# A change to a kernel

A Trainium2 kernel in raw Bass. Each change is traced through the code before it is run; then its result is given, and at the end why.

## The inputs

From the reference program:

~~~python
D_MODEL = 1024
BATCH = 1
SEQ = 512
DEPTH = 1
N_MEM = 256
D_MIX = D_MODEL
D_MLSTM = D_MIX // 2
N_MLSTM_HEADS = 4
MLSTM_HEAD_DIM = D_MLSTM // N_MLSTM_HEADS
MLSTM_CHUNK = 128
CONV_WIDTH = 5
D_GMLP = D_MIX - D_MLSTM
N_GMLP_GROUPS = 4
GMLP_GROUP_DIM = D_GMLP // N_GMLP_GROUPS
GMLP_CHUNK = 128
N_GATES = 4 * N_MLSTM_HEADS
PROJ_COLS = 4 * D_MLSTM + N_GATES + 2 * D_GMLP
N_XATTN_HEADS = 4
XATTN_HEAD_DIM = D_MODEL // N_XATTN_HEADS
N_EXPERT_GROUPS = 4
EXPERTS_PER_GROUP = 8
N_EXPERTS = N_EXPERT_GROUPS * EXPERTS_PER_GROUP
TOP_K_IN_GROUP = 2
D_EXPERT = D_MODEL // 2
MOE_BLOCK = 128
RMS_EPS = 1e-6
LN_EPS = 1e-5
NEG_INIT = -1e30
DEPTH_2 = 2
N_BRANCH = 4
BRANCH_WIDTH = 256
HEAD_DIM = 64
N_HEADS = BRANCH_WIDTH // HEAD_DIM
MLA_Q_RANK = 256
MLA_KV_RANK = 128
MLA_NOPE_DIM = 64
MLA_ROPE_DIM = 32
MLA_V_DIM = BRANCH_WIDTH // N_HEADS
ROPE_BASE = 10000.0
CONV_CH = BRANCH_WIDTH
CONV_WIDTH_2 = 31
FORGET_BIAS_INIT = 3.0
Q_BLOCK = 128
N_GROUPS = 4
TOP_K = 2
def setup_inputs(seed=0):
    out = dict(first_inputs(seed))
    for name, value in second_inputs(seed + 1).items():
        if name != "x":
            out[name + "_2"] = value
    return out
def setup_inputs(seed=0):
    import zlib
    import numpy as np
    out = dict(_drawn_inputs(seed))
    spreads = {}
    factors = {'conv_b': 4.621,
     'ln_v_b': 3.822,
     'b_rg': 3.634,
     'b_re': 4.284,
     'b_gate_2': 8.0,
     'b_forget_2': 64.0,
     'mla_q_norm_2': 8.0,
     'mla_kv_norm_2': 8.0,
     'conv_b_2': 5.443,
     'conv_ln_g_2': 8.0,
     'conv_ln_b_2': 7.07,
     'b_router_group_2': 6.294,
     'b_router_expert_2': 5.291}
    for name, (base, spread) in spreads.items():
        noise = np.random.default_rng([zlib.crc32(name.encode()), seed]).standard_normal(out[name].shape)
        drawn = base * np.exp(spread * noise) if base else spread * noise
        out[name] = jnp.asarray(drawn.astype(out[name].dtype))
    for name, factor in factors.items():
        out[name] = (out[name] * factor).astype(out[name].dtype)
    return out
~~~

## The kernel

This version passes the check below. Parts that the changes do not touch are left out, as marked.

~~~python
from contextlib import ExitStack
import numpy as np
import concourse.bass as bass
from concourse import mybir
from concourse.alu_op_type import AluOpType as ALU
P = 128
F32 = mybir.dt.float32
F32R = mybir.dt.float32r
HI, LO = 0, 1
I32 = mybir.dt.int32
U32 = mybir.dt.uint32
ACT = mybir.ActivationFunctionType
# ... lines 13 to 15 left out
S = 512
DC = D // P
TT = S // P
NE = 32
NG = 4
EPG = NE // NG
SLOTS = 64
MAX_BLOCKS = NE + 2 * S // SLOTS
TABLE = MAX_BLOCKS + 5
# ... lines 25 to 30 left out
    def sb(self, name, shape, dtype=F32, side=None):
        return self.stack.enter_context(self.nc.sbuf_tensor(f"{self.name}_{name}", shape, dtype, side=side))
    def sem(self, name):
        handle = self.nc.alloc_semaphore(f"{self.name}_{name}")
        self.sems.append(handle)
        return handle
# ... lines 37 to 44 left out
        self.engine, self.semaphore, self.count = engine, semaphore, 0
# ... lines 46 to 51 left out
class Item:
    def __init__(self, chunk, operands, rows, n, engine, out):
        self.chunk, self.operands, self.rows, self.n, self.engine, self.out = chunk, operands, rows, n, engine, out
WIDTH = 256
FIRST = 4
def dense(nc, name, k, chunks, items, raw_ring=3, side=None, before=None, act_side=None, pe_side=None, banks=8,
# ... lines 58 to 63 left out
    for it in items:
# ... lines 65 to 68 left out
    with Stage(nc, name) as st:
# ... lines 70 to 89 left out
        with nc.Block() as block:
# ... lines 91 to 99 left out
            def _(pe):
                if before is not None:
                    before.pe(pe)
                for i, it in enumerate(items):
                    if i >= banks:
                        pe.wait_ge(emptied[items[i - banks].engine], nth[i - banks])
                    pairs = it.operands(w[:, it.chunk % 2])
                    if i > 0 or before is None:
                        wait_low(pe, it.chunk)
                    for j, (stationary, moving) in enumerate(pairs):
# ... lines 110 to 114 left out
                        last = nc.tensor.matmul(ps[0:it.rows, i % banks, 0:it.n], stationary, moving,
                                                start=j == 0, stop=j == len(pairs) - 1)
# ... lines 117 to 120 left out
            def _(act):
                def first_high(n):
                    if n == 0:
                        act.wait_ge(landed[0], 16)
                    span = slice(n * step, (n + 1) * step)
# ... lines 126 to 138 left out
                for c in range(len(chunks)):
                    if c + 1 < len(chunks):
                        high(c + 1)
                    for i, it in enumerate(items):
                        if it.chunk == c and it.engine == "act":
                            act.wait_ge(bank_full, i + 1)
                            it.out(nc.scalar, ps[0:it.rows, i % banks, 0:it.n]).then_inc(emptied["act"], 1)
# ... lines 146 to 150 left out
            def _(dve):
                def first_low(n):
                    dve.wait_ge(first_high_ready, n + 1)
                    span = slice(n * step, (n + 1) * step)
# ... lines 155 to 166 left out
                for c in range(len(chunks)):
                    if c + 1 < len(chunks):
                        low(c + 1)
                    for i, it in enumerate(items):
                        if it.chunk == c and it.engine == "dve":
                            dve.wait_ge(bank_full, i + 1)
                            it.out(nc.vector, ps[0:it.rows, i % banks, 0:it.n]).then_inc(emptied["dve"], 1)
# ... lines 174 to 177 left out
PARTS = ((HI, HI), (HI, LO), (LO, HI))
# ... lines 179 to 184 left out
class TurnSplit:
# ... lines 186 to 194 left out
    def pe(self, pe):
        for c in range(self.n):
            for t in range(self.tiles):
                last = self.nc.tensor.transpose(self.bank(c)[:, t * P:(t + 1) * P], self.src(t, c), self.k["ident"][:])
# ... lines 199 to 215 left out
        vec = self.nc.vector
# ... lines 217 to 266 left out
def plain(nc, out, gain=None):
    def f(eng, src):
        if eng is nc.scalar:
            return eng.activation(out, src, ACT.Identity, scale=1.0 if gain is None else gain)
        if gain is None:
            return eng.tensor_copy(out, src)
        return eng.tensor_scalar(out, src, gain, None, ALU.mult)
# ... lines 274 to 315 left out
        self.column, self.mask, self.row, self.shift, self.add = column, mask, row, shift, add
# ... lines 317 to 323 left out
def attention(nc, name, k, kind, units, query, key, value, out, dv, scale, branches=None):
    ps, ident, vec, sca = k["ps"], k["ident"], nc.vector, nc.scalar
    U = len(units)
    late = 1 if kind in ("stick", "mlstm") else 0
    with Stage(nc, name) as st:
# ... lines 329 to 354 left out
        def wait(eng, sem, value):
            if value > 0:
                eng.wait_ge(sem, value)
# ... lines 358 to 360 left out
        with nc.Block() as block:
# ... lines 362 to 366 left out
            def _(pe):
                for n in range(steps):
                    if n < U:
# ... lines 370 to 372 left out
                        pairs = list(zip(qs, ks)) if isinstance(qs, list) else [(qs, ks)]
                        for j, (q, kk) in enumerate(pairs):
                            last = nc.tensor.matmul(scores(n), q, kk, start=j == 0, stop=j == len(pairs) - 1)
# ... lines 376 to 379 left out
                    if 0 <= m < U:
# ... lines 381 to 383 left out
                        for c in range((u.hi - u.lo) // P):
                            last = nc.tensor.transpose(ps[:, 2 + m % 2, c * P:(c + 1) * P], pr[:, m % 2, c * P:(c + 1) * P],
                                                       ident[:])
# ... lines 387 to 441 left out
            def _(dve):
                link = Chain(dve, chain)
                for n in range(steps):
# ... lines 445 to 447 left out
                    if n < U:
                        u = units[n]
                        w_ = u.hi - u.lo
                        one = slice(n, n + 1)
# ... lines 452 to 494 left out
                    if 0 <= m < U:
                        u = units[m]
                        one = slice(m, m + 1)
# ... lines 498 to 514 left out
def constants(nc, st, ps):
    k = {"ps": ps}
    for n, shape, dt in (("ident", [P, P], F32), ("ones", [P, P], F32), ("before", [P, P], F32), ("upto", [P, P], F32),
                         ("after", [P, P], F32), ("mask_le", [P, 2 * S - P], F32), ("mask_lt", [P, 2 * S - P], F32),
                         ("iota_e", [P, NE], F32), ("group_of", [P, NE], F32), ("iota", [P, SLOTS], F32), ("choice", [P, 2, TT], F32), ("second", [P, 1], F32)):
        k[n] = st.sb(n, shape, dt)
    return k
def make_constants(nc, k, pool, made):
# ... lines 523 to 525 left out
    for n in ("ident", "mask_le", "mask_lt", "mask_ge"):
        g.memset(k[n][:], 0.0)
    g.memset(k["second"][:], -2.0)
    g.iota(k["iota_e"][:], [[1, NE]], 0, 0, allow_small_or_imprecise_dtypes=True)
# ... lines 530 to 535 left out
    g.affine_select(k["ident"][:], k["ident"][:], [[-1, P]], ALU.not_equal, 1.0, 0, 1)
# ... lines 537 to 543 left out
def start_up(nc, k, x, rows_of_x, h, columns, column_rows, loads, col):
    vec, sca = nc.vector, nc.scalar
    with Stage(nc, "up") as st:
# ... lines 547 to 553 left out
        with nc.Block() as block:
# ... lines 555 to 566 left out
            def _(dve):
                link = Chain(dve, chain)
                vec.memset(r[:, 4, :], 1.0).then_inc(cleared, 1)
                def squares(t):
                    at = slice(t, t + 1)
# ... lines 572 to 576 left out
                    link(vec.scalar_tensor_tensor(r[:, 3, at], mv[:, t, 0:1], mv[:, t, 0:1], mv[:, t, 1:2], ALU.mult, ALU.add))
                    vec.tensor_scalar(r[:, 0, at], r[:, 3, at], 1e-6, None, ALU.add).then_inc(mean_ready, 1)
# ... lines 579 to 601 left out
        self.st, self.w_gate_up, self.w_down, self.ff = st, w_gate_up, w_down, ff
# ... lines 603 to 628 left out
class Router:
    def __init__(self, st, w_rg, b_rg, w_re, b_re):
        self.w = st.sb("router", [P, DC, NG + NE])
        self.bias = st.sb("router_bias", [P, NG + NE])
        self.loads = [(self.w[:, :, 0:NG], w_rg.rearrange("(c p) n -> p c n", p=P)),
                      (self.w[:, :, NG:], w_re.rearrange("(c p) n -> p c n", p=P)),
                      (self.bias[:, 0:NG], b_rg.partition_broadcast(P)), (self.bias[:, NG:], b_re.partition_broadcast(P))]
def moe(nc, name, k, x, rows_dram, h_rows, gain, ring, router, norm, alpha=1.0):
    FF = ring.ff
    NF = FF // P
    RING = ring.n
    TURNS, TAIL = NE // RING, NE % RING
    HALF = FF // 2
    HF = HALF // P
    ident, ps = k["ident"], k["ps"]
    y_dram = nc.dram_tensor(f"{name}_dram_y", [4 * S, D // 2], F32).ap()
    spare_dram = nc.dram_tensor(f"{name}_dram_spare", [4, SLOTS], F32).ap()
    with Stage(nc, name) as st:
# ... lines 647 to 655 left out
        logits = st.sb("logits", [P, TT, NG + NE])
# ... lines 657 to 666 left out
        hot = st.sb("hot", [P, 2, TT, NE])
        both = st.sb("both", [P, TT, NE])
# ... lines 669 to 672 left out
        nblk = st.sb("nblk", [P, 3, NE])
        ends = st.sb("ends", [P, 3, NE])
        slot = st.sb("slot", [P, TT, NE])
        picked = st.sb("picked", [P, 2, TT, NE])
        slotf = st.sb("slotf", [P, 2 * TT])
        blk = st.sb("blk", [P, 3, 2 * TT])
# ... lines 679 to 685 stand in the diff
        choicecur = [st.sb(f"choicecur{n}", [P, 1], U32) for n in range(2)]
        tokcur = [st.sb(f"tokcur{n}", [SLOTS, 1], U32) for n in range(2)]
        aside = st.sb("aside", [1, 1])
        rows_stored = st.sem("rows_stored")
        chain = st.sem("dve_chain")
        diff_ready = st.sem("diff_ready")
        exp_ready = st.sem("exp_ready")
        hot_ready = st.sem("hot_ready")
        counts_ready = st.sem("counts_ready")
        rank_ready = st.sem("rank_ready")
        table_ready = st.sem("table_ready")
# ... lines 697 to 701 left out
        choicecur_ready = st.sem("choicecur_ready")
# ... lines 703 to 707 left out
        gu_ready = st.sem("gate_up_ready")
# ... lines 709 to 713 left out
        y_copied = st.sem("y_copied")
        y_stored = [st.sem(f"y_stored{n}") for n in range(2)]
        back_landed = [st.sem(f"back_landed{n}") for n in range(2 * TT)]
        back_used = st.sem("back_used")
        added = st.sb("added", [P, 6, TT])
        (centred, squared, mean_ready, root_ready, factors_ready, normed) = (
# ... lines 720 to 726 stand in the diff
        ps_y = ps[:, 5, :]
        ps_tok = ps[:, 6, 0:TABLE]
        def blocks_of(eng, e):
# ... lines 730 to 735 stand in the diff
                if h_rows is not None:
                    sp.dma_start(rows_dram.rearrange("(t p) d -> p t d", p=P), h_rows).then_inc(rows_stored, 16)
                ring.load_first(sp, ring.late)
                sp.wait_ge(table_ready, 2)
                def refill(turn_, s):
                    e = turn_ * RING + s
                    end = sp.value_load(table[0:1, 1, bass.ds(e, 1)], min_val=1, max_val=MAX_BLOCKS)
                    sp.wait_ge(gu_ready, end * 2)
                    ring.load(sp, e + RING, s, 0)
                    sp.wait_ge(y_ready, end)
                    ring.load(sp, e + RING, s, 1)
                with sp.Fori(0, TURNS - 1) as turn_:
                    for s in range(RING):
# ... lines 749 to 770 stand in the diff
                for t in range(TT):
                    last = nc.tensor.matmul(ps[:, 5, 0:NE], k["ones"][:], both[:, t, :], start=t == 0, stop=t == TT - 1)
                last.then_inc(counts_ready, 1)
                rank = ps[:, 7, 0:TT * NE].rearrange("p (t e) -> p t e", e=NE)
                nc.tensor.matmul(rank[:, 0:TT, :], k["before"][:], both[:], start=True, stop=False)
# ... lines 776 to 785 left out
                pe.wait_ge(table_ready, 2)
                def turn():
                    nc.tensor.matmul(ps_turn[:, 0:SLOTS], gathered[:, 0:P], ident[0:SLOTS, 0:SLOTS], start=True, stop=True)
                    for c in range(1, DC):
                        last = nc.tensor.transpose(ps_turn[:, c * SLOTS:(c + 1) * SLOTS], gathered[:, c * P:(c + 1) * P],
                                                   ident[0:SLOTS, 0:SLOTS])
                    last.then_inc(turned, 1)
                def turn_hid(g, q):
                    pe.wait_ge(hid_ready, g * 2 + (q + 1))
                    for f in range(HF):
                        last = nc.tensor.matmul(ps_hid[q][:, f * SLOTS:(f + 1) * SLOTS],
                                                hid[SLOTS:P, q, f * P:(f + 1) * P], ident[SLOTS:P, SLOTS:P],
# ... lines 798 to 803 left out
                def expert(turn_, s):
                    pe.wait_ge(ring.landed[s][0], (turn_ + 1) * 16)
                    with pe.Fori(0, blocks_of(pe, turn_ * RING + s)):
                        g = pe.snap(done)
                        pe.wait_ge(xT_ready, g + 1)
                        for q in range(2):
                            span = slice(q * HALF, (q + 1) * HALF)
# ... lines 811 to 815 left out
                            last.then_inc(gu_ready, 1)
# ... lines 817 to 821 left out
                        pe.wait_ge(y_copied, g + 1)
# ... lines 823 to 831 left out
                with pe.Fori(0, TURNS) as turn_:
                    for s in range(RING):
                        expert(turn_, s)
                for s in range(TAIL):
                    expert(TURNS, s)
            @block.scalar
            def _(act):
                act.wait_ge(diff_ready, 1)
                nc.scalar.activation(expd[:], diff[:], ACT.Exp).then_inc(exp_ready, 1)
                act.wait_ge(table_ready, 2)
                done = act.alloc_register(f"{name}_done")
                act.reg_mov(done, 0)
                with act.Fori(0, NE) as e:
                    with act.Fori(0, blocks_of(act, e)):
                        g = act.snap(done)
                        for q in range(2):
                            act.wait_ge(gu_ready, g * 2 + (q + 1))
# ... lines 849 to 857 left out
                def square(t):
                    act.wait_ge(centred, t + 1)
                    sca.activation(junk[:, t, :], x[:, t, :], ACT.Square,
                                   bias=added[:, 1, t:t + 1] if norm.centre else 0.0,
                                   accum_out=added[:, 2, t:t + 1]).then_inc(squared, 1)
                def rescale(t):
                    act.wait_ge(factors_ready, t + 1)
                    if norm.centre:
# ... lines 866 to 877 left out
            def _(dve):
                link = Chain(dve, chain)
                vec = nc.vector
                def rounded(out, src, scale, shift, least=0.0):
                    link(vec.tensor_scalar(out[0], src, scale, shift, ALU.mult, ALU.add))
                    link(vec.tensor_scalar(out[1], out[0], ROUND, None, ALU.add))
                    link(vec.tensor_scalar(out[2], out[1], -ROUND, least, ALU.add, ALU.max))
                    return out[2]
                dve.sem_inc(y_copied, 1)
                vec.memset(landing[:], 0.0).then_inc(landing_cleared, 1)
                link(vec.memset(gpad[:], -BIG * 1e8))
                link(vec.tensor_tensor(logits[:], ps[:, 4, 0:TT * (NG + NE)].rearrange("p (t n) -> p t n", t=TT),
                                       router.bias[:].unsqueeze(1).to_broadcast([P, TT, NG + NE]), ALU.add))
# ... lines 891 to 895 left out
                link(vec.tensor_tensor(gmask, k["group_of"][:].unsqueeze(1).to_broadcast([P, TT, NE]),
                                       gidxf[:].to_broadcast([P, TT, NE]), ALU.is_equal))
# ... lines 898 to 904 left out
                for j in range(2):
                    link(vec.tensor_tensor(hot[:, j], k["iota_e"][:].unsqueeze(1).to_broadcast([P, TT, NE]),
                                           eidxf[:, :, j:j + 1].to_broadcast([P, TT, NE]), ALU.is_equal))
# ... lines 908 to 913 left out
                blocks = rounded([nblk[:, n] for n in range(3)], ps[:, 5, 0:NE], 1.0 / SLOTS, 0.5 - 0.5 / SLOTS, 1.0)
                link(vec.tensor_tensor_scan(ends[:, 0], blocks, blocks, 0.0, ALU.add, ALU.bypass))
                link(vec.tensor_tensor(ends[:, 1], ends[:, 0], blocks, ALU.subtract))
                link(vec.tensor_scalar(ends[:, 2], ends[:, 1], float(SLOTS), None, ALU.mult))
                dve.wait_ge(rank_ready, 1)
                link(vec.tensor_tensor(slot[:], ps[:, 7, 0:TT * NE].rearrange("p (t e) -> p t e", e=NE),
                                       ends[:, 2:3].to_broadcast([P, TT, NE]), ALU.add))
# ... lines 921 to 923 left out
                in_block = rounded([blk[:, n] for n in range(3)], slotf[:], 1.0 / SLOTS, 0.5 / SLOTS - 0.5)
# ... lines 925 to 929 left out
                link(vec.tensor_tensor(flat, k["iota"][:, 0:TABLE].unsqueeze(1).to_broadcast([P, 2 * TT, TABLE]),
                                       in_block.unsqueeze(2).to_broadcast([P, 2 * TT, TABLE]), ALU.is_equal))
                vec.tensor_tensor(flat, flat, k["choice"][:].rearrange("p j t -> p (j t)").unsqueeze(2).to_broadcast(
                    [P, 2 * TT, TABLE]), ALU.mult).then_inc(hot_slots_ready, 1)
# ... lines 934 to 940 stand in the diff
                link(vec.scalar_tensor_tensor(part[:, 3], ps_tok, -1.0, part[:, 1], ALU.add, ALU.add))
                vec.tensor_tensor(tokcol[:], part[0:SLOTS, 3], part[0:SLOTS, 0], ALU.add).then_inc(tokcol_ready, 1)
                link(vec.tensor_scalar(part[:, 2], ps_tok, 2.0, k["second"][:], ALU.mult, ALU.add))
                vec.tensor_tensor(choicecol[:], part[:, 2], part[:, 0], ALU.add).then_inc(choicecol_ready, 1)
# ... lines 945 to 967 left out
                with dve.Fori(0, NE) as e:
                    with dve.Fori(0, blocks_of(dve, e)):
# ... lines 970 to 974 left out
                        dve.wait_ge(y_stored[0], (g + 4) // 2 * 16)
                        dve.wait_ge(y_stored[1], (g + 3) // 2 * 16)
                        dve.wait_ge(y_ready, g + 1)
                        vec.tensor_scalar(y[:, bass.ds(g % 2, 1)].rearrange("p one d -> p (one d)"), ps_y,
                                          1.0, None, ALU.mult).then_inc(y_copied, 1)
                        dve.wait_ge(rows_gathered[0], (g + 4) // 2 * 16)
                        dve.wait_ge(rows_gathered[1], (g + 3) // 2 * 16)
                        vec.tensor_scalar(gathered[:], landing[:, bass.ds(g % 2, 1)].rearrange("p one d -> p (one d)"),
                                          1.0, None, ALU.mult).then_inc(rows_staged, 1)
                        dve.reg_add(done, done, 1)
                g = dve.snap(done)
                dve.wait_ge(choicecur_ready, g)
                dve.wait_ge(y_stored[0], (g + 4) // 2 * 16)
                dve.wait_ge(y_stored[1], (g + 3) // 2 * 16)
                dve.sem_inc(y_copied, 1)
                def add(t, j):
                    dve.wait_ge(back_landed[j * TT + t], 16)
                    if j:
                        dve.wait_ge(back_used, t + 1)
                    form = (x[:, t, :], ring.back(j)[:, t, :], weight[:, j, t:t + 1], x[:, t, :], ALU.mult, ALU.add)
                    if not j:
                        vec.scalar_tensor_tensor(*form).then_inc(back_used, 1)
                    elif norm.centre:
# ... lines 998 to 1001 left out
                def mean(t):
                    dve.wait_ge(squared, t + 1)
                    vec.tensor_scalar(added[:, 3, t:t + 1], added[:, 2, t:t + 1], 1.0 / D, norm.eps, ALU.mult, ALU.add
                                      ).then_inc(mean_ready, 1)
                def factors(t):
                    at = slice(t, t + 1)
                    dve.wait_ge(root_ready, t + 1)
                    if norm.centre:
                        link(vec.reciprocal(added[:, 4, at], added[:, 3, at]))
                        vec.tensor_tensor(added[:, 5, at], added[:, 1, at], added[:, 4, at], ALU.mult).then_inc(factors_ready, 1)
                    else:
                        vec.reciprocal(added[:, 4, at], added[:, 3, at]).then_inc(factors_ready, 1)
                def finish(t):
                    if norm.out is not None:
# ... lines 1016 to 1023 stand in the diff
                    if t + 1 < TT:
                        add(t + 1, 0)
                    mean(t)
                    if t + 1 < TT:
                        add(t + 1, 1)
                    factors(t)
                    if t:
                        finish(t - 1)
                finish(TT - 1)
            @block.gpsimd
            def _(pool):
                def step_aside():
                    nc.gpsimd.tensor_tensor(aside[:], ident[0:1, 0:1], ident[0:1, 0:1], ALU.mult)
                def gather(n, p):
                    nc.gpsimd.tensor_copy(tokcur[p][:], tokcol[:, bass.ds(n, 1)]).then_inc(tokcur_ready, 1)
                    pool.wait_ge(tokcur_ready, n + 1)
                    step_aside()
                    nc.gpsimd.indirect_dma_start(landing[:, p], None, rows_dram, bass.IndirectOffsetOnAxis(tokcur[p][:], 0),
                                                 bounds_check=S - 1, oob_is_err=False).then_inc(rows_gathered[p], 16)
                def store(n, p):
# ... lines 1044 to 1049 stand in the diff
                    pool.wait_ge(rows_stored, 16)
                pool.wait_ge(landing_cleared, 1)
                pool.wait_ge(tokcol_ready, 1)
                for n in range(2):
                    gather(n, n)
                for n in range(4):
                    nc.gpsimd.dma_start(spare_dram[n:n + 1], ident[0:1, 0:SLOTS]).then_inc(y_stored[n % 2], 16)
# ... lines 1057 to 1059 left out
                pool.wait_ge(table_ready, 2)
                n_pairs = pairs_of_blocks(pool)
                with pool.Fori(0, n_pairs) as pair:
                    for p in range(2):
# ... lines 1064 to 1073 stand in the diff
class Columns:
    def __init__(self, sizes):
        self.at, n = {}, 0
        for name, width in sizes:
            self.at[name] = (n, n + width)
# ... lines 1079 to 1122 left out
                    nc.tensor.matmul(backward, k["after"][:], ls[:, :, after_from:nf], start=True, stop=False)
# ... lines 1124 to 1127 left out
def spread_rows(nc, name, k, r, n, rows):
    ps = k["ps"]
    with Stage(nc, name) as st:
        full = st.sem("bank_full")
        emptied = [st.sem("emptied_by_act"), st.sem("emptied_by_dve")]
        with nc.Block() as block:
            @block.tensor
            def _(pe):
                for j in range(n):
                    for t in range(TT):
                        last = nc.tensor.matmul(ps[:, j, t * P:(t + 1) * P], r[:, t, j:j + 1].to_broadcast([P, P]),
                                                k["ident"][:], start=True, stop=True)
                    last.then_inc(full, 1)
            @block.scalar
            def _(act):
                for j in range(0, n, 2):
                    act.wait_ge(full, j + 1)
                    nc.scalar.activation(rows[:, j, :], ps[:, j, :], ACT.Identity)
            @block.vector
            def _(dve):
                for j in range(1, n, 2):
                    dve.wait_ge(full, j + 1)
                    nc.vector.tensor_copy(rows[:, j, :], ps[:, j, :])
def mixer_one(nc, k, x, col, i):
    ps, vec, sca = k["ps"], nc.vector, nc.scalar
    H, DH = 4, P
    with Stage(nc, "mix") as sx:
# ... lines 1155 to 1159 left out
        with Stage(nc, "mixa") as sa:
# ... lines 1161 to 1170 left out
            func = lambda out, f: lambda eng, src: eng.activation(out, src, f)
# ... lines 1172 to 1174 left out
            def output_gates(t, a):
                def out(eng, src):
                    if a:
                        eng.copy(gates[:, t, :], src[:, 248:264])
                    return eng.activation(o[:, t, a:min(a + 264, 512)], src[:, 0:min(264, 512 - a)], ACT.Sigmoid)
# ... lines 1180 to 1183 left out
            for c in range(4):
                cs = slice(c % 2 * WIDTH, (c % 2 + 1) * WIDTH)
# ... lines 1186 to 1188 left out
            for c in range(2):
                cs = slice(c * WIDTH, (c + 1) * WIDTH)
# ... lines 1191 to 1195 left out
            rows = raw[:, :, 0:S]
# ... lines 1197 to 1205 left out
            pair = lambda ap: ap[:].rearrange("p t (q h) -> p t q h", h=4)
# ... lines 1207 to 1216 left out
            def by_dve(dve, c, emptied):
# ... lines 1218 to 1235 left out
                if c == 6:
                    dve.wait_ge(emptied["act"], 12)
                    link(vec.tensor_tensor(gates[:], gates[:], k["rows"]["gate_b"].unsqueeze(1).to_broadcast([P, TT, 16]),
                                           ALU.add))
                    vec.tensor_copy(pair(f), g4[:, :, 1::2, :]).then_inc(f_ready, 1)
                    for t in range(TT):
                        vec.tensor_tensor(o[:, t, :], o[:, t, :], k["rows"]["g_head"], ALU.mult)
# ... lines 1243 to 1254 left out
                if c == 9:
# ... lines 1256 to 1270 left out
                    vec.tensor_tensor(pair(r), g4[:, :, 0::2, :], pair(b), ALU.subtract).then_inc(r_ready, 1)
                if c == 10:
                    dve.wait_ge(silu_ready, 2)
                    dve.wait_ge(emptied["act"], 28)
                    for t in range(TT):
                        dve.wait_ge(mixed, t + 1)
                        for g in range(4):
                            cs = slice(g * P, (g + 1) * P)
# ... lines 1279 to 1282 left out
                    for j in range(8):
                        dve.wait_ge(rows_full, j + 1)
                        vec.tensor_copy(rows[:, j, :], row_bank(j)).then_inc(rows_ready, 1)
# ... lines 1286 to 1301 left out
            def by_pe(pe, n):
# ... lines 1303 to 1307 left out
                    nc.tensor.matmul(backward, k["after"][:], ls[:, :, 4:8], start=True, stop=False)
# ... lines 1309 to 1321 left out
                for j in range(2 * (n - 34), 2 * (n - 33)) if 34 <= n <= 37 else ():
# ... lines 1323 to 1328 left out
                    for t in range(TT):
                        last = nc.tensor.matmul(row_bank(j)[:, t * P:(t + 1) * P], r[:, t, j:j + 1].to_broadcast([P, P]),
                                                k["ident"][:], start=True, stop=True)
# ... lines 1332 to 1335 left out
            for h in range(H):
                for t in range(TT):
# ... lines 1338 to 1340 left out
                    units.append(Unit(h, t, 0, hi, n, k["mask_le"][:, off:off + hi], rows[:, h, 0:hi], b[:, t, h:h + 1]))
                    lo = t * P
                    units.append(Unit(h, t, lo, S, n + 1, k["mask_ge"][:, S - P:S - P + S - lo], rows[:, 4 + h, lo:],
# ... lines 1344 to 1347 left out
            with Stage(nc, "mixg") as st:
# ... lines 1349 to 1352 left out
                with nc.Block() as block:
# ... lines 1354 to 1369 left out
                    def _(dve):
# ... lines 1371 to 1375 left out
                        for t in range(TT):
# ... lines 1377 to 1380 left out
                            for h in range(H):
                                cs = slice(h * P, (h + 1) * P)
# ... lines 1383 to 1386 left out
def project_onto(nc, name, k, hT, w, x, alpha, before):
    chunks = [chunk_of(w, a, a + WIDTH) for a in range(0, D, WIDTH)]
    items = []
    for c in range(D // WIDTH):
        for t in range(TT):
            xs = x[:, t, c * WIDTH:(c + 1) * WIDTH]
            items.append(by_token(c, hT, t, 0, WIDTH, "dve", lambda eng, src, xs=xs: eng.scalar_tensor_tensor(
                xs, xs, alpha, src, ALU.mult, ALU.add)))
    dense(nc, name, k, chunks, items, before=before)
def project_route(nc, name, k, hT, w_dram, x, alpha, before, router, ring, eps, rows, turned_rows, gain, bias=None,
                  finish=None, store=None, raw_ring=3, residual=None, first=None):
    ps, vec, sca = k["ps"], nc.vector, nc.scalar
# ... lines 1399 to 1402 left out
    with Stage(nc, name) as st:
# ... lines 1404 to 1429 left out
        logits = ps[:, 4, 0:TT * (NG + NE)].rearrange("p (t n) -> p t n", t=TT)
        with nc.Block() as block:
            @block.sync
            def _(sp):
# ... lines 1434 to 1439 left out
                if finish is not None:
                    sp.wait_ge(before.low_ready, before.n)
                    for n, r_ in enumerate(residual[1]):
                        sp.dma_start(residual[0][:, n], r_.partition_broadcast(P)).then_inc(residual_landed, 16)
                    for n in range(2):
                        sp.dma_start(finish[0][:, n], finish[1 + n].partition_broadcast(P)).then_inc(row_landed, 16)
# ... lines 1446 to 1449 left out
                if store is not None:
                    for t in range(TT):
                        sp.wait_ge(normed, t + 1)
                        sp.dma_start(store[t * P:(t + 1) * P], rows(t)).then_inc(stored[t % 2], 16)
# ... lines 1454 to 1456 left out
            def _(pe):
                def project(c, t):
# ... lines 1459 to 1463 left out
                    pairs = [(hT[:, p, q, t * P:(t + 1) * P], w[:, c % 2, r_, q, :]) for q in range(DC) for p, r_ in PARTS]
                    for j, (stationary, moving) in enumerate(pairs):
# ... lines 1466 to 1470 left out
                        last = nc.tensor.matmul(ps[:, i % 8, 0:WIDTH], stationary, moving,
                                                start=j == 0, stop=j == len(pairs) - 1)
                    last.then_inc(bank_full, 1)
                def turn_rows(t):
# ... lines 1475 to 1478 left out
                    for c in range(DC):
                        last = nc.tensor.transpose(ps[:, 2 * (t % 2) + c // 4, c % 4 * P:(c % 4 + 1) * P],
                                                   rows(t)[:, c * P:(c + 1) * P], k["ident"][:])
# ... lines 1482 to 1504 left out
            def _(act):
                def first_high(n):
                    if n == 0:
                        act.wait_ge(landed[0] if first is None else first[1], 16)
                    span = slice(n * step, (n + 1) * step)
# ... lines 1510 to 1515 left out
                def norm(t):
# ... lines 1517 to 1522 left out
                    if bias is None:
                        sca.activation(rows(t), x[:, t, :], ACT.Identity, scale=r[:, 2, t:t + 1]).then_inc(normed, 1)
                    else:
                        sca.activation(rows(t), x[:, t, :], ACT.Identity, scale=r[:, 2, t:t + 1],
# ... lines 1527 to 1545 left out
                for t in range(TT - 1):
                    norm(t)
                out(0)
                norm(TT - 1)
# ... lines 1550 to 1552 left out
            def _(dve):
                link = Chain(dve, chain)
                def first_low(n):
                    dve.wait_ge(first_high_ready, n + 1)
                    span = slice(n * step, (n + 1) * step)
# ... lines 1558 to 1574 left out
                def factors(t):
                    at = slice(t, t + 1)
                    link(vec.bn_aggr(mv[:, t, :], stats[:, t]))
                    if bias is None:
                        link(vec.scalar_tensor_tensor(r[:, 4, at], mv[:, t, 0:1], mv[:, t, 0:1], mv[:, t, 1:2], ALU.mult, ALU.add))
                        vec.tensor_scalar(r[:, 0, at], r[:, 4, at], eps, None, ALU.add).then_inc(mean_ready, 1)
                    else:
                        vec.tensor_scalar(r[:, 0, at], mv[:, t, 1:2], eps, None, ALU.add).then_inc(mean_ready, 1)
                    dve.wait_ge(root_ready, t + 1)
                    if bias is None:
                        vec.reciprocal(r[:, 2, at], r[:, 1, at]).then_inc(factors_ready, 1)
                    else:
                        link(vec.reciprocal(r[:, 2, at], r[:, 1, at]))
                        vec.scalar_tensor_tensor(r[:, 3, at], mv[:, t, 0:1], -1.0, r[:, 2, at], ALU.mult, ALU.mult
# ... lines 1589 to 1634 left out
def cross_attention(nc, k, x, col, i, router, ring, rows_dram):
    MT = i["mem"].shape[1] // P
    M = MT * P
    with Stage(nc, "xa") as sx:
        h = sx.sb("h", [P, TT, D])
        hT = sx.sb("hT", [P, 2, DC, S], F32R)
        with Stage(nc, "xb") as sb:
# ... lines 1642 to 1654 left out
            eng = lambda n: "act" if n % 2 else "dve"
            for c in range(4):
                for j in range(2):
                    items.append(by_feature(c, hT, j * P, eng(j), plain(nc, qT[:, 2 * c + j, :])))
            for c in range(4):
                for j in range(2):
                    items.append(by_feature(4 + c, mT, j * P, eng(j), plain(nc, kT[:, 2 * c + j, :]), n=M))
            for c in range(4):
                for t in range(MT):
                    items.append(by_token(8 + c, mT, t, 0, WIDTH, eng(t), plain(nc, v[:, t, c * WIDTH:(c + 1) * WIDTH])))
# ... lines 1665 to 1678 left out
class Rope:
# ... lines 1680 to 1684 left out
    def angles(self, dve):
        vec, k, ang = self.nc.vector, self.k, self.ang
# ... lines 1687 to 1691 left out
        link = Chain(dve, self.chain)
        link(vec.tensor_copy(self.pf[:], k["positions"][:]))
        link(vec.tensor_tensor(ang[:, 0], self.pf[:].unsqueeze(2).to_broadcast([P, TT, 16]),
                               k["rows"]["inv_freq"].unsqueeze(1).to_broadcast([P, TT, 16]), ALU.mult))
# ... lines 1696 to 1707 left out
def token_mixer(nc, name, k, x, col, i, l, router, ring, row, norm):
    ps, vec, sca = k["ps"], nc.vector, nc.scalar
    alpha = (2.0 * 2) ** 0.25
    H = 4
    with Stage(nc, name) as sx:
# ... lines 1713 to 1717 left out
        with Stage(nc, name + "a") as sa:
# ... lines 1719 to 1726 left out
            with Stage(nc, name + "v") as sc:
# ... lines 1728 to 1753 left out
                eng = lambda n: "act" if n % 2 else "dve"
# ... lines 1755 to 1769 left out
                for t in range(TT):
                    items.append(by_token(6, hT, t, 0, 256, eng(t), plain(nc, sbv[:, t, :])))
# ... lines 1772 to 1777 left out
                        return e.tensor_tensor(fxf[:, t, :], src[:, 256:260], k["rows"][f"b_forget{l}"], ALU.add)
# ... lines 1779 to 1788 left out
                def linked(eng, semaphore):
                    if eng not in links:
                        links[eng] = Chain(eng, semaphore)
# ... lines 1792 to 1866 left out
                def by_pe(pe, n):
# ... lines 1868 to 1874 left out
                    for at, (part, t) in enumerate(MLA.get(n, ())):
# ... lines 1876 to 1878 left out
                        if n > 17:
                            pe.wait_ge(mla_out, 3 * (n - 18) + at + 1)
# ... lines 1881 to 1903 left out
                def by_act(act, n, emptied):
# ... lines 1905 to 1921 left out
                    for at, (part, t) in enumerate(MLA.get(n, ())):
                        act.wait_ge(mla_full, 3 * (n - 17) + at + 1)
# ... lines 1924 to 1963 left out
                                    last = nc.tensor.transpose(ps[0:96, j, t * P:(t + 1) * P], src[:, t, j % H, :], k["ident"][:])
# ... lines 1965 to 1986 left out
            with Stage(nc, name + "f") as sf:
                b = sf.sb("b", [P, TT, 4])
                r = sf.sb("r", [P, TT, 4])
                rows = sf.sb("rows", [P, 4, S])
# ... lines 1991 to 2103 left out
        vec = self.nc.vector
        def link(instruction):
            self.chained += 1
            instruction.then_inc(self.dve_chain, 1)
            dve.wait_ge(self.dve_chain, self.chained)
# ... lines 2109 to 2144 left out
def program(nc, i, out, dump=None):
    with ExitStack() as ctx:
        ps = ctx.enter_context(nc.psum_tensor("ps", [P, 8, 512], F32))
        with Stage(nc, "all") as st:
# ... lines 2149 to 2179 left out
            with Stage(nc, "m3") as s3:
# ... lines 2181 to 2186 left out
                norm = Norm(False, 1e-6, (col("g_final"),), (gain_row("g_final"),))
                moe(nc, "e0", k, x, rows_dram, None, col("g_moe"), ring, router, norm)
            dump and dump("first", x)
            for l in range(2):
                with Stage(nc, f"r{l}") as sr:
# ... lines 2192 to 2198 left out
                    norm = Norm(True, 1e-5, () if l else (col("ln2_g0"), col("ln2_b0")),
# ... lines 2200 to 2227 left out
def by_partition(w):
    layers, experts, rows, width = w.shape
# ... lines 2230 to 2254 left out
~~~

## The check

Each version is built for the chip and then run in the instruction-level simulator with its race detector on. The run must end, and the outputs must be finite and agree with the reference within bounds. A version can fail by a data race, a semaphore race, a deadlock, NaN or inf, wrong values, a read of memory that it has not written, or a refusal by the build. The simulator fills memory that was never written with NaN and refuses most reads of bytes that still belong to an earlier tile. The race detector takes semaphore waits and drains, with what follows from them, as order. Queue order serves between TensorE's matmuls and transposes, except in the row-tile case below; on another engine it does not order a compute instruction's write after an earlier compute instruction's read, whatever the distance. It also counts as data races, when nothing orders them, two engines on one PSUM bank and 32-partition quadrant, reads included; two matmuls from different row tiles of one tiling mode into one bank and quadrant; and two Pool instructions in which different Q7 cores both read or both write the same 16 partitions, the cores being counted from each operand's start partition. A wait on an engine's compute instruction covers its earlier compute instructions. Most reads of SBUF or PSUM bytes last written under another tensor's name are refused, padding included.

## Change 1, to the kernel above

~~~diff
--- before.py
+++ after.py
@@ -679,7 +679,7 @@
         pos = st.sb("pos", [P, 2 * TT])
         pairs = st.sb("pairs", [1, 3, 1])
         table = st.sb("table", [1, 2, NE], I32)
-        pair_table = st.sb("pair_table", [1, 1], I32)
+        pair_table = st.sb("pair_table", [1, 2], I32)
         part = st.sb("part", [P, 4, TABLE])
         tokcol = st.sb("tokcol", [SLOTS, TABLE], U32)
         choicecol = st.sb("choicecol", [P, TABLE], U32)
@@ -720,7 +720,8 @@
             st.sem(n) for n in ("centred", "squared", "mean_ready", "root_ready", "factors_ready", "normed"))
         if norm.out is not None:
             norm_rows = ring.gu[2][:].rearrange("p m c f -> p (m c f)")[:, 0:2 * D].rearrange("p (n d) -> p n d", n=2)
-            norm_rows_landed, finished, out_stored = (st.sem(n) for n in ("norm_rows_landed", "finished", "out_stored"))
+            norm_rows_landed, grown, finished, half_finished, out_stored = (
+                st.sem(n) for n in ("norm_rows_landed", "grown", "finished", "half_finished", "out_stored"))
         ps_turn = ps[:, 0, :]
         ps_gu = [ps[:, 1 + q, 0:HALF] for q in range(2)]
         ps_hid = [ps[:, 3 + q, 0:HF * SLOTS] for q in range(2)]
@@ -730,6 +731,8 @@
             return eng.value_load(table[0:1, 0, bass.ds(e, 1)], min_val=1, max_val=S // SLOTS)
         def pairs_of_blocks(eng):
             return eng.value_load(pair_table[0:1, 0:1], min_val=1, max_val=MAX_BLOCKS // 2)
+        def full_pairs(eng):
+            return eng.value_load(pair_table[0:1, 1:2], min_val=1, max_val=MAX_BLOCKS // 2)
         with nc.Block() as block:
             @block.sync
             def _(sp):
@@ -749,22 +752,28 @@
                         refill(turn_, s)
                 for s in range(TAIL):
                     refill(TURNS - 1, s)
-                n_pairs = pairs_of_blocks(sp)
-                for n in range(2):
-                    sp.wait_ge(y_stored[n], n_pairs * 16 + 32)
+                if norm.out is not None:
+                    read = sp.value_load(table[0:1, 1, (TURNS - 1) * RING + 2:(TURNS - 1) * RING + 3], min_val=1, max_val=MAX_BLOCKS)
+                    sp.wait_ge(gu_ready, read * 2)
+                    for n in range(2):
+                        sp.dma_start(norm_rows[:, n], norm.rows[n].partition_broadcast(P)).then_inc(norm_rows_landed, 16)
+                n_pairs, n_full = pairs_of_blocks(sp), full_pairs(sp)
+                sp.wait_ge(y_stored[1], n_full * 16 + 32)
+                sp.wait_ge(y_stored[0], n_pairs * 16 + 32)
                 for t in range(TT):
                     for j in range(2):
                         a = 2 * S * j + 2 * P * t
                         sp.dma_start(ring.back(j)[:, t, :], y_dram[a:a + 2 * P].rearrange("(p h) d -> p (h d)", p=P)
                                      ).then_inc(back_landed[j * TT + t], 16)
-                    if norm.out is not None and t == 0:
-                        for n in range(2):
-                            sp.dma_start(norm_rows[:, n], norm.rows[n].partition_broadcast(P)).then_inc(norm_rows_landed, 16)
                 if norm.out is not None:
-                    for t in range(TT):
+                    for t in range(TT - 1):
                         sp.wait_ge(finished, t + 1)
                         sp.dma_start(norm.out[t * P:(t + 1) * P], x[:, t, :]).then_inc(out_stored, 16)
-                    sp.wait_ge(out_stored, 16 * TT)
+                    for h in range(2):
+                        sp.wait_ge(half_finished, h + 1)
+                        sp.dma_start(norm.out[(TT - 1) * P:TT * P, h * 512:(h + 1) * 512],
+                                     x[:, TT - 1, h * 512:(h + 1) * 512]).then_inc(out_stored, 16)
+                    sp.wait_ge(out_stored, 16 * (TT + 1))
             @block.tensor
             def _(pe):
                 pe.wait_ge(hot_ready, 1)
@@ -934,7 +943,9 @@
                 vec.tensor_copy(table[0:1, 0], blocks[0:1]).then_inc(table_ready, 1)
                 vec.tensor_copy(table[0:1, 1], ends[0:1, 0])
                 n_pairs = rounded([pairs[:, n] for n in range(3)], ends[0:1, 0, NE - 1:NE], 0.5, 0.25)
-                vec.tensor_copy(pair_table[:], n_pairs).then_inc(table_ready, 1)
+                vec.tensor_copy(pair_table[0:1, 0:1], n_pairs)
+                n_full = rounded([pairs[:, n] for n in range(3)], ends[0:1, 0, NE - 1:NE], 0.5, -0.25)
+                vec.tensor_copy(pair_table[0:1, 1:2], n_full).then_inc(table_ready, 1)
                 dve.wait_ge(tokT_ready, 1)
                 vec.tensor_scalar(part[:, 0], ps_tok, 1.0, float(4 * S + 2), ALU.is_lt, ALU.mult)
                 link(vec.tensor_scalar(part[:, 1], ps_tok, float(S), float(-S), ALU.is_gt, ALU.mult))
@@ -1016,8 +1027,13 @@
                         dve.wait_ge(normed, t + 1)
                         if t == 0:
                             dve.wait_ge(norm_rows_landed, 32)
-                        link(vec.tensor_tensor(x[:, t, :], x[:, t, :], norm_rows[:, 0], ALU.mult))
-                        vec.tensor_tensor(x[:, t, :], x[:, t, :], norm_rows[:, 1], ALU.add).then_inc(finished, 1)
+                        vec.tensor_tensor(x[:, t, :], x[:, t, :], norm_rows[:, 0], ALU.mult).then_inc(grown, 1)
+                        if t == TT - 1:
+                            dve.wait_ge(grown, TT)
+                            for h in range(2):
+                                part_ = slice(h * 512, (h + 1) * 512)
+                                vec.tensor_tensor(x[:, t, part_], x[:, t, part_], norm_rows[:, 1, part_], ALU.add
+                                                  ).then_inc(half_finished, 1)
                 add(0, 0)
                 add(0, 1)
                 for t in range(TT):
@@ -1044,6 +1060,7 @@
                     nc.gpsimd.tensor_copy(choicecur[p][:], choicecol[:, bass.ds(n, 1)]).then_inc(choicecur_ready, 1)
                     pool.wait_ge(choicecur_ready, n + 1)
                     step_aside()
+                    pool.wait_ge(y_copied, n + 2)
                     nc.gpsimd.indirect_dma_start(y_dram, bass.IndirectOffsetOnAxis(choicecur[p][:], 0), y[:, p], None,
                                                  bounds_check=4 * S - 1, oob_is_err=False).then_inc(y_stored[p], 16)
                 if h_rows is not None:
@@ -1064,10 +1081,15 @@
                         n = pair * 2 + p
                         pool.wait_ge(rows_staged, n + 2)
                         gather(n + 3, 1 - p)
-                        pool.wait_ge(y_copied, n + 2)
+                        pool.wait_ge(y_stored[p], pair * 16 + 32)
                         store(n, p)
+                if norm.out is not None:
+                    for t in range(TT - 1):
+                        pool.wait_ge(grown, t + 1)
+                        nc.gpsimd.tensor_tensor(x[:, t, :], x[:, t, :], norm_rows[:, 1], ALU.add).then_inc(finished, 1)
                 for n in range(2):
                     pool.wait_ge(rows_gathered[n], n_pairs * 16 + 32 - 16 * n)
+                    pool.wait_ge(y_stored[n], n_pairs * 16 + 32)
 class Norm:
     def __init__(self, centre, eps, columns, rows, out=None):
         self.centre, self.eps, self.columns, self.rows, self.out = centre, eps, columns, rows, out
~~~

### Trace

1. Hunks in order.
- `pair_table` grows to [1, 2] I32.
- New semaphores `grown`, `half_finished`.
- New `full_pairs` loader on column 1.
- SP: `norm_rows` loads move ahead of the `y_stored` waits, behind `gu_ready >= read * 2`. `y_stored[1]` is awaited at `n_full * 16 + 32`. The last output tile goes out in two halves, and the final count is `16 * (TT + 1)`.
- DVE: `n_full` is formed in `pairs`, and the second `table_ready` increment moves to it.
- `finish`: the multiply increments `grown`, and only the last tile's add stays on DVE.
- Pool `store`: `y_copied >= n + 2` now stands after the `choicecur` copy. The loop waits for `y_stored[p] >= pair * 16 + 32` instead. Pool gains adds for t = 0..2 and final `y_stored` waits.

2. Pair counts, with B blocks, 32 to 48. B = 33: 16.5 + 0.25 rounds to 17, and 16.5 - 0.25 rounds to 16. B = 32: 16.25 and 15.75 both give 16. `n_full` = floor(B/2) is within 1..24. Does reusing `pairs` overwrite the copy's source? `rounded` writes `pairs[:, 2]` only after two `link` waits, which cover the earlier copy. Both loaders run after `table_ready >= 2`, whose increment is the last of the four copies. Closed.

3. SP's store waits. Odd blocks below B number floor(B/2), two spare stores add 32, so `n_full * 16 + 32` takes in every real odd block. For B = 33 the excess store n = 33 may still be in flight while SP reads `y_dram`. Its slots are empty: `part[:, 0]` gives 2050 and `choicecol` at least 2050 - 2 = 2048, above the bound 2047, so no row is written. The new Pool wait makes stores of one parity follow each other, so a single store meets each SP threshold. The finding here is no fault.

4. Norm rows. `norm_rows` lies in `ring.gu[2]`. The awaited expert is `(TURNS - 1) * RING + 2`, and `gu_ready >= end * 2` covers the PE reads up to its last block. A later tail load into slot 2 would need `TAIL` above 2; the ring size is in left-out lines. The first reader waits for `norm_rows_landed >= 32`, and Pool inherits that through `grown`.

5. `finish`. t = 0: multiply, `grown` 1, Pool adds `norm_rows[:, 1]`, `finished` 1, SP stores. t = 3: DVE waits for `grown >= 4`, then two adds of columns 0:512 and 512:1024. Out count: 3 + 2 = 5 DMAs, 80 = 16 * 5. Pool operands are SBUF, which is legal. Each tile's Pool add is the only access between its multiply and its output DMA. Nothing left open.

6. Can `choicecur[p]` be overwritten while store n - 2 uses it? The loop waits for `y_stored[p] >= pair * 16 + 32`: pair 0 needs 32 (the two spares), pair 1 needs 48 (store n - 2). Closed. That wait also replaces only part of what stood there. The removed `pool.wait_ge(y_copied, n + 2)` came before the copy that increments `choicecur_ready`; it now comes after.

7. Who uses `choicecur_ready`? After its loop DVE runs `dve.wait_ge(choicecur_ready, g)`, two `y_stored` waits, then `dve.sem_inc(y_copied, 1)`, with g = B. Before the change, `choicecur_ready = B` meant that Pool had passed `y_copied >= B + 1`, so the last y copy had finished. With the wait moved, does anything else give that?

8. `y_copied` by hand for B = 32. Start: 1. Copy g makes g + 2, so copy 31 makes 33, and the final `sem_inc` makes 34. Store 31 waits for 33. If `sem_inc` lands before copy 31's increment, 32 + 1 = 33 already meets store 31's wait with `y[:, 1]` still being written.

9. Could `rows_staged` carry the order? At g = 0 DVE waits for `rows_gathered[0] >= 32`, gathers 0 and 2, and stages `landing` slot 0, so it stages block 2. Blocks 0 and 1 were therefore staged in the left-out prologue. The loop's count agrees: Pool at n = 0 waits for `rows_staged >= 2` and then overwrites landing 1, block 1's place. Iteration g makes `rows_staged` g + 3. For n = 31 Pool waits for 33, made at g = 30. That precedes copy 31, so it does not cover it. The total B + 2 also fits an odd B, whose n = B needs B + 2.

10. The other waits for B = 32. `y_stored[0] >= 36 // 2 * 16 = 288`: two spares plus 16 even stores, the last being store 30, which waits for `y_copied >= 32`, copy 30. `y_stored[1] >= 35 // 2 * 16 = 272`: 15 odd stores, the last being store 29. In iteration 31 the waits after copy 31 need gathers 0 to 32. Gather 32 is issued at n = 29 and gather 33 at n = 30, both independent of copy 31. For B = 33, `y_stored[0] >= 288` reaches store 30 and `y_stored[1] >= 288` reaches store 31, still short of copy 32.

11. Does DVE queue order itself put `sem_inc` behind the copy? The Trainium skill's PSUM page says that a semaphore operation is a sequencer instruction, for which earlier instructions are only dispatched, not complete. The two `tensor_scalar`s of the last iteration are followed by register work and waits already shown satisfiable. No drain is printed. So `sem_inc` and copy B - 1's increment are unordered, and either can bring `y_copied` to B + 1.

12. Deadlock check: store B (odd B) needs `y_copied >= B + 2`. DVE gives it after `choicecur_ready >= B` and earlier stores only, so no cycle arises. The adds, counts and norm loads stand. The finding is the lost ordering at the tail of `y_copied`. It arises for every B, and the same gap would let store B - 1 read `y` too early. The ambiguous wait is the direct fault, so a semaphore race is expected ahead of the data race that follows from it.

Verdict before the run: it fails with a semaphore race (chance of passing: 14 in 100).

### Result

The version failed with a semaphore race.

~~~text
SemaphoreRace: DVE (I-7022) increments semaphore 132:e0_y_copied from 35 to 36 and is not ordered after Pool (I-7162)'s wait for it >= 35, which can be met by DVE (I-6990) (incremented it to 35) and also by this update: on hardware the wait may pass after either.
~~~

## Trying a fix

Steps 8 and 11 found this. With B = 34, Pool's wait for 35 is store 33's `y_copied >= n + 2`; I-6990 is copy 33, I-7022 the closing `sem_inc`. The repair must order that increment after copy 33's, so DVE waits for `g + 1` before it.

~~~diff
--- before.py
+++ after.py
@@ -998,4 +998,5 @@
                 dve.wait_ge(y_stored[0], (g + 4) // 2 * 16)
                 dve.wait_ge(y_stored[1], (g + 3) // 2 * 16)
+                dve.wait_ge(y_copied, g + 1)
                 dve.sem_inc(y_copied, 1)
                 def add(t, j):
~~~

The opening increment and B copies bring `y_copied` to B + 1 = `g + 1`, so the new wait ends without the closing increment and cannot deadlock. The increment then follows everything that store B - 1 counts, and for odd B it still releases store B. The moved Pool wait stays. The remaining risk is a fault hidden so far in the later code: the early `norm_rows` load, whose ring size is not printed, or the Pool adds. Chance of passing: 83 in 100.

The patched version passed the check.

The run confirms that the closing increment, placed after copy B - 1's increment, is no longer ambiguous to Pool; a chip run was not made. The patch cures the fault: `g + 1` is exactly the opening increment plus B copies, so no order beyond the missing one is added. It gives up only DVE's passage to the closing increment before its last copy ends. No result names the odd-B case.

## Why change 1 failed

For a wait for at least a count, an uncounted increment is safe if it is ordered after the wait, or after the increments that the wait counted. Before the change `choicecur_ready` supplied the first; the patch supplies the second.

A chip is exposed too: an early increment could release store B - 1 before copy B - 1 has written `y`. Stale rows on a chip: not run.

The trace in hindsight. The verdict was right. Step 7 decided it by asking what `choicecur_ready` still proved once the wait had moved. Step 8 showed with counts how the closing increment can release the store, and steps 9 to 11 ruled out `rows_staged`, the other waits and queue order as what keeps it back.

Step 10 is false in "need gathers 0 to 32": at g = 31 the thresholds are 35 // 2 * 16 = 272 and 34 // 2 * 16 = 272, 17 gathers of each parity, so gathers 0 to 33. Gather 33 is issued at n = 30, and the conclusion holds.

Step 9 inferred the staging in the left-out prologue from the printed waits, and step 4 left the ring size open. The patched version ran without a fault there, but its pass does not show the ring size. The early read of `y` named in step 12 is closed with the same wait, since store B - 1 can no longer be released by the closing increment.

To carry over. When a wait moves past an increment, list every engine that waits on that increment and recount what it still proves, especially before a bare `sem_inc` at a loop's tail.
